# Retention rotation moved to another PSUM bank with alternating SBUF buffers, and the attention half of the mix split spread over four steps

A Trainium2 kernel in raw Bass, reviewed for correctness before it was run.

## The reference

~~~python
import math
import jax, jax.numpy as jnp
from jax import lax
import numpy as np
D_MODEL = 1024
BATCH = 1
SEQ = 512
DEPTH = 1
CHUNK = 64
MIX_WIDTH = D_MODEL
A_HEADS = 8
A_KV_HEADS = 2
A_HEAD_DIM = 64
A_WIDTH = A_HEADS * A_HEAD_DIM
WINDOW = 128
WINDOW_CHUNKS = max(1, round(WINDOW / CHUNK))
B_HEADS = 4
B_KEY_DIM = 128
B_VAL_DIM = 128
B_WIDTH = B_HEADS * B_VAL_DIM
ROPE_BASE = 10000.0
GN_EPS = 1e-5
REL_BUCKETS = 32
REL_MAX_DIST = 128
N_GROUPS = 4
EXPERTS_PER_GROUP = 4
N_EXPERTS = N_GROUPS * EXPERTS_PER_GROUP
TOP_K_IN_GROUP = 2
D_EXPERT = 512
RMS_EPS = 1e-6
IN_SPLITS = [A_WIDTH, A_KV_HEADS * A_HEAD_DIM, A_KV_HEADS * A_HEAD_DIM,
             B_HEADS * B_KEY_DIM, B_HEADS * B_KEY_DIM, B_WIDTH, B_WIDTH]
IN_COLS = sum(IN_SPLITS)
kernel_name = "hymba_swa_sink_retention_hier_moe"
def rms_norm(x, g):
    xf = x.astype(jnp.float32)
    y = xf * lax.rsqrt(jnp.mean(xf * xf, axis=-1, keepdims=True) + RMS_EPS)
    return (y * g.astype(jnp.float32)).astype(x.dtype)
def t5_bucket(rel):
    nb = REL_BUCKETS // 2
    max_exact = nb // 2
    ret = jnp.where(rel > 0, nb, 0)
    n = jnp.abs(rel)
    large = max_exact + (jnp.log(jnp.maximum(n, 1).astype(jnp.float32) / max_exact)
                         / math.log(REL_MAX_DIST / max_exact) * (nb - max_exact)).astype(jnp.int32)
    large = jnp.minimum(large, nb - 1)
    return ret + jnp.where(n < max_exact, n, large)
def band_chunks(t, n_prev):
    nC = t.shape[1]
    tp = jnp.pad(t, ((0, 0), (n_prev, 0), (0, 0), (0, 0), (0, 0)))
    return jnp.concatenate([tp[:, i:i + nC] for i in range(n_prev + 1)], axis=2)
def swa_gqa_sinks(q, k, v, sinks, rel_bias):
    B, S = q.shape[:2]
    nC = S // CHUNK
    G = A_HEADS // A_KV_HEADS
    n_prev = WINDOW_CHUNKS - 1
    L = WINDOW_CHUNKS * CHUNK
    qc = q.reshape(B, nC, CHUNK, A_KV_HEADS, G, A_HEAD_DIM)
    kb = band_chunks(k.reshape(B, nC, CHUNK, A_KV_HEADS, A_HEAD_DIM), n_prev)
    vb = band_chunks(v.reshape(B, nC, CHUNK, A_KV_HEADS, A_HEAD_DIM), n_prev)
    s = jnp.einsum('bcqhgd,bcshd->bchgqs', qc, kb) * (A_HEAD_DIM ** -0.5)
    i = jnp.arange(CHUNK)[:, None]
    j = jnp.arange(L)[None, :]
    bias = rel_bias.astype(jnp.float32)[t5_bucket(j - n_prev * CHUNK - i)]
    bias = bias.transpose(2, 0, 1).reshape(A_KV_HEADS, G, CHUNK, L)
    c = jnp.arange(nC)[:, None, None]
    valid = j[None] >= (n_prev - c) * CHUNK
    s = jnp.where(valid[None, :, None, None], s + bias, -1e30)
    sink = sinks.astype(jnp.float32).reshape(A_KV_HEADS, G)[None, None, :, :, None, None]
    m = jnp.maximum(jnp.max(s, axis=-1, keepdims=True), sink)
    p = jnp.exp(s - m)
    denom = jnp.sum(p, axis=-1, keepdims=True) + jnp.exp(sink - m)
    o = jnp.einsum('bchgqs,bcshd->bcqhgd', p / denom, vb)
    return o.reshape(B, S, A_WIDTH)
def rotary(t):
    S, D = t.shape[1], t.shape[-1]
    half = D // 2
    inv = ROPE_BASE ** (-jnp.arange(half, dtype=jnp.float32) / half)
    ang = jnp.arange(S, dtype=jnp.float32)[:, None] * inv[None]
    cos = jnp.cos(ang)[None, :, None]
    sin = jnp.sin(ang)[None, :, None]
    t1, t2 = t[..., :half], t[..., half:]
    return jnp.concatenate([t1 * cos - t2 * sin, t1 * sin + t2 * cos], axis=-1)
def chunkwise_retention(q, k, v):
    B, S = q.shape[:2]
    nC = S // CHUNK
    log_g = jnp.log(1.0 - 2.0 ** (-5.0 - jnp.arange(B_HEADS, dtype=jnp.float32)))
    n = jnp.arange(CHUNK, dtype=jnp.float32)
    d_intra = jnp.exp(log_g[:, None, None] * jnp.abs(n[:, None] - n[None, :]))
    q_dec = jnp.exp(log_g[None, :] * (n[:, None] + 1.0))
    k_dec = jnp.exp(log_g[None, :] * (CHUNK - 1.0 - n[:, None]))
    c_dec = jnp.exp(log_g * CHUNK)
    qc = q.reshape(B, nC, CHUNK, B_HEADS, B_KEY_DIM)
    kc = k.reshape(B, nC, CHUNK, B_HEADS, B_KEY_DIM)
    vc = v.reshape(B, nC, CHUNK, B_HEADS, B_VAL_DIM)
    sc = jnp.einsum('bcnhd,bcmhd->bchnm', qc, kc) * d_intra[None, None]
    intra = jnp.einsum('bchnm,bcmhe->bcnhe', sc, vc)
    def step(R, xs):
        q_i, k_i, v_i = xs
        out = jnp.einsum('bnhd,bhde->bnhe', q_i, R) * q_dec[None, :, :, None]
        R = R * c_dec[None, :, None, None] + jnp.einsum(
            'bmhd,bmhe->bhde', k_i * k_dec[None, :, :, None], v_i)
        return R, out
    R0 = jnp.zeros((B, B_HEADS, B_KEY_DIM, B_VAL_DIM), jnp.float32)
    xs = (qc.transpose(1, 0, 2, 3, 4), kc.transpose(1, 0, 2, 3, 4), vc.transpose(1, 0, 2, 3, 4))
    _, cross = lax.scan(step, R0, xs)
    return (intra + cross.transpose(1, 0, 2, 3, 4)).reshape(B, S, B_HEADS, B_VAL_DIM)
def head_group_norm(o, g):
    mu = jnp.mean(o, axis=-1, keepdims=True)
    var = jnp.mean(jnp.square(o - mu), axis=-1, keepdims=True)
    y = (o - mu) * lax.rsqrt(var + GN_EPS)
    return y.reshape(o.shape[0], o.shape[1], -1) * g.astype(jnp.float32)
def hierarchical_moe(h, rg_w, rg_b, re_w, re_b, w_gate, w_up, w_down):
    hf = h.astype(jnp.float32)
    p_group = jax.nn.softmax(hf @ rg_w.astype(jnp.float32) + rg_b.astype(jnp.float32), axis=-1)
    g_prob, g_idx = lax.top_k(p_group, 1)
    e_logits = (hf @ re_w.astype(jnp.float32) + re_b.astype(jnp.float32)).reshape(
        -1, N_GROUPS, EXPERTS_PER_GROUP)
    sel = jnp.take_along_axis(e_logits, g_idx[:, :, None], axis=1)[:, 0]
    top_p, top_i = lax.top_k(jax.nn.softmax(sel, axis=-1), TOP_K_IN_GROUP)
    w = g_prob * top_p / jnp.sum(top_p, axis=-1, keepdims=True)
    ids = g_idx * EXPERTS_PER_GROUP + top_i
    combine = jnp.einsum('tk,tke->te', w, jax.nn.one_hot(ids, N_EXPERTS, dtype=jnp.float32))
    out = jnp.zeros(hf.shape, jnp.float32)
    for e in range(N_EXPERTS):
        y = (jax.nn.silu(h @ w_gate[e]) * (h @ w_up[e])) @ w_down[e]
        out = out + combine[:, e:e + 1] * y.astype(jnp.float32)
    return out
def hybrid_layer(x, norm1_g, w_in, attn_sinks, rel_bias, ret_gn_g, w_out,
                 norm2_g, rg_w, rg_b, re_w, re_b, w_gate, w_up, w_down):
    B, S, _ = x.shape
    h = rms_norm(x, norm1_g)
    proj = (h @ w_in).astype(jnp.float32)
    qa, ka, va, qb, kb, vb, gb = jnp.split(proj, list(np.cumsum(IN_SPLITS)[:-1]), axis=-1)
    y_a = swa_gqa_sinks(qa.reshape(B, S, A_HEADS, A_HEAD_DIM),
                        ka.reshape(B, S, A_KV_HEADS, A_HEAD_DIM),
                        va.reshape(B, S, A_KV_HEADS, A_HEAD_DIM), attn_sinks, rel_bias)
    qr = rotary(qb.reshape(B, S, B_HEADS, B_KEY_DIM))
    kr = rotary(kb.reshape(B, S, B_HEADS, B_KEY_DIM)) * (B_KEY_DIM ** -0.5)
    o_b = chunkwise_retention(qr, kr, vb.reshape(B, S, B_HEADS, B_VAL_DIM))
    y_b = jax.nn.silu(gb) * head_group_norm(o_b, ret_gn_g)
    mix = jnp.concatenate([y_a, y_b], axis=-1).astype(x.dtype)
    x = x + (mix @ w_out).astype(x.dtype)
    h2 = rms_norm(x, norm2_g).reshape(B * S, -1)
    y = hierarchical_moe(h2, rg_w, rg_b, re_w, re_b, w_gate, w_up, w_down)
    return x + y.reshape(B, S, -1).astype(x.dtype)
def setup_inputs(seed: int = 0) -> dict:
    key = jax.random.key(seed)
    ks = jax.random.split(key, 17)
    f = jnp.float32
    nrm = lambda k, shape, s: jax.random.normal(k, shape, f) * s
    return {
        "x": nrm(ks[0], (BATCH, SEQ, D_MODEL), 1.0),
        "norm1_g": 1.0 + nrm(ks[1], (DEPTH, D_MODEL), 0.01),
        "w_in": nrm(ks[2], (DEPTH, D_MODEL, IN_COLS), D_MODEL ** -0.5),
        "attn_sinks": nrm(ks[3], (DEPTH, A_HEADS), 0.5),
        "rel_bias": nrm(ks[4], (REL_BUCKETS, A_HEADS), 0.5),
        "ret_gn_g": 1.0 + nrm(ks[5], (DEPTH, B_WIDTH), 0.01),
        "w_out": nrm(ks[6], (DEPTH, MIX_WIDTH, D_MODEL), MIX_WIDTH ** -0.5),
        "norm2_g": 1.0 + nrm(ks[7], (DEPTH, D_MODEL), 0.01),
        "router_group_w": nrm(ks[8], (DEPTH, D_MODEL, N_GROUPS), D_MODEL ** -0.5),
        "router_group_b": nrm(ks[9], (DEPTH, N_GROUPS), 0.01),
        "router_expert_w": nrm(ks[10], (DEPTH, D_MODEL, N_EXPERTS), D_MODEL ** -0.5),
        "router_expert_b": nrm(ks[11], (DEPTH, N_EXPERTS), 0.01),
        "w_gate": nrm(ks[12], (DEPTH, N_EXPERTS, D_MODEL, D_EXPERT), D_MODEL ** -0.5),
        "w_up": nrm(ks[13], (DEPTH, N_EXPERTS, D_MODEL, D_EXPERT), D_MODEL ** -0.5),
        "w_down": nrm(ks[14], (DEPTH, N_EXPERTS, D_EXPERT, D_MODEL), D_EXPERT ** -0.5),
        "final_norm_g": 1.0 + nrm(ks[15], (D_MODEL,), 0.01),
    }
def reference(x, norm1_g, w_in, attn_sinks, rel_bias, ret_gn_g, w_out, norm2_g,
              router_group_w, router_group_b, router_expert_w, router_expert_b,
              w_gate, w_up, w_down, final_norm_g):
    for l in range(DEPTH):
        x = hybrid_layer(x, norm1_g[l], w_in[l], attn_sinks[l], rel_bias, ret_gn_g[l],
                         w_out[l], norm2_g[l], router_group_w[l], router_group_b[l],
                         router_expert_w[l], router_expert_b[l], w_gate[l], w_up[l], w_down[l])
    return rms_norm(x, final_norm_g)
_drawn_inputs = setup_inputs
def setup_inputs(seed=0):
    import zlib
    import numpy as np
    out = dict(_drawn_inputs(seed))
    spreads = {}
    factors = {'norm1_g': 3.044,
     'attn_sinks': 64.0,
     'ret_gn_g': 5.344,
     'norm2_g': 4.455,
     'router_group_b': 36.768,
     'router_expert_b': 16.765,
     'final_norm_g': 32.846}
    for name, (base, spread) in spreads.items():
        noise = np.random.default_rng([zlib.crc32(name.encode()), seed]).standard_normal(out[name].shape)
        drawn = base * np.exp(spread * noise) if base else spread * noise
        out[name] = __import__('jax').numpy.asarray(drawn.astype(out[name].dtype))
    for name, factor in factors.items():
        out[name] = (out[name] * factor).astype(out[name].dtype)
    return out
~~~

## The kernel before

This version passed the check below.

Parts that the change does not touch are left out, as marked.

~~~python
from contextlib import ExitStack
import math
import numpy as np
import concourse.bass as bass
from concourse import mybir
P = 128
ALU = mybir.AluOpType
ACT = mybir.ActivationFunctionType
F32 = mybir.dt.float32
F32R = mybir.dt.float32r
I32 = mybir.dt.int32
BF16 = mybir.dt.bfloat16
AX_X = mybir.AxisListType.X
D = 1024
S = 512
T = S // P
KD = D // P
CHUNK = 64
A_HEADS, A_DIM = 8, 64
B_HEADS, B_DIM = 4, 128
N_GROUPS, PER_GROUP = 4, 4
E = N_GROUPS * PER_GROUP
F = 512
KF = F // P
N_LOGITS = N_GROUPS + E
RMS_EPS, GN_EPS = 1e-6, 1e-5
REL_BUCKETS, REL_MAX_DIST = 32, 128
REL_LEN = 320
REL_ZERO = 191
WIN = 3 * CHUNK
GRAN = 2048
SEG = 512
NA, NB, NO = 3, 8, 4
N1 = NA + NB + NO
RING1, RING2, SPLIT = 4, 12, 3
PER_E = 6
N2 = PER_E * E
UNITS = (S // P - 1) * E
QUARTER = P // 4
START_FILL = (2, 4, 5)
NO_ROW = 4096
C_IDENT, C_ORDER, C_SLOT, C_DESC, C_KEEP = 0, 128, 256, 320, 340
C_UPPER, C_COS, C_DECAY, C_BUCKET, C_END = 340, 468, 980, 2004, 2324
O_QA, O_KA, O_VA = 8192, 10240, 10752
O_QKB, O_VB, O_GB, O_MIX = 11264, 13312, 14336, 15360
O_BIAS, O_DECAY, O_ROT = 19456, 20992, 22016
O_P, O_PT = 22528, 23552
O_XG = 24576
O_SCM, O_TMP, O_COS, O_GN = 24576, 25856, 26368, 26880
O_GAIN = 26624
O_KS = O_SCM + 704
ARENA = 27648
STEPS = [(g, t) for g in range(1, N1 - 2) for t in range(T)] + [(g, t) for t in range(T) for g in (N1 - 2, N1 - 1)]
TURN_V_SLOT = 1
SCORE_SLOTS = tuple(range(0, 16, 2))
DENOM_SLOTS = tuple(range(2, 18, 2))
TURN_SLOTS = tuple(range(3, 19, 2))
VALUE_SLOTS = tuple(range(6, 22, 4))
ROTATE_SLOTS = (4, 5, 7, 9, 20, 22, 23, 25)
ROT_SLOTS = (5, 7, 9, 11, 22, 23, 25, 26)
ROT_BANKS = (4, 4, 4, 4, 5, 6, 5, 6)
RET_SCORE_SLOTS = (18, 20, 27, 29)
MASK_SLOTS = (18, 20, 27, 31)
RET_VALUE_SLOTS = (20, 22, 31, 32)
VALUE_BANKS = (6, 6, 6, 7)
EXP_SLOTS = tuple(range(1, 17, 2))
SILU_SLOT = 16
RET_BANKS = (7, 4, 7, 4)
MIX_A_SLOT, MIX_B_SLOT = 28, 35
TURN_X2_STEPS = ((N1 - 3, 1), (N1 - 3, 2), (N1 - 3, 3), (N1 - 2, 0), (N1 - 2, 1), (N1 - 2, 2), (N1 - 2, 3))
LOGIT_STEPS = ((N1 - 3, 2), (N1 - 3, 3), (N1 - 2, 0), (N1 - 1, 0), (N1 - 1, 1), (N1 - 1, 2), (N1 - 1, 3))
QK_LAST, VG_LAST = (4, 8), (6, 10)
SCM_OFF = (0, 512, 896, 1152)
TWO_PART_OUT = (NA + NB, NA + NB + 2)
PLACE_BANKS = (0, 6, 2, 4)
def log_gamma(h):
    return math.log(1.0 - 2.0 ** (-5.0 - h))
def split_value(g):
    return 4 * (g + 1) if g < N1 + 2 else 4 * (N1 + 2) + (g - N1 - 1)
def tile_value(g, t):
    return STEPS.index((g, t)) + 1 + T if g else t + 1
def used_value(g):
    return tile_value(g, T - 1) if g < N1 else 4 * N1 + (g - N1 + 1)
def w1_value(g):
    return 16 * sum(2 if NA <= h < NA + NB or h in TWO_PART_OUT else 1 for h in range(g % RING1, g + 1, RING1))
def probs_value(u):
    return u + 1 if u < 2 else 2 * u
def build(nc, x, norm1_g, w_in, attn_sinks, rel_bias, ret_gn_g, w_out, norm2_g, rg_w, rg_b, re_w, re_b,
          w_gate, w_up, w_down, final_g, table, out):
    ctx = ExitStack()
    with ctx:
# ... lines 92 to 97 left out
        def sem(name):
            return ctx.enter_context(nc.semaphore(name))
        def dram(name, shape, dt):
            return nc.dram_tensor(name, shape, dt, kind="Internal").ap()
# ... lines 102 to 124 left out
        ps = ctx.enter_context(nc.psum_tensor("ps", [P, 8, 512], F32))
        def region(o, n):
            return arena[:, o:o + n]
        ident = keep[:, C_IDENT:C_IDENT + P]
        order = keep[:, C_ORDER:C_ORDER + P]
        slot_base = keep[:, C_SLOT:C_SLOT + T * E]
        desc = keep[:, C_DESC:C_DESC + 4 * (N_GROUPS + 1)].rearrange("p (g e) -> p g e", e=4)
        qa_t = region(O_QA, 2048).rearrange("p (j s) -> p j s", j=4)
        ka_t = region(O_KA, 512)
        ka_s = region(O_KS, 512)
        va = region(O_VA, 512).rearrange("p (t c) -> p t c", t=T)
        qkb_t = region(O_QKB, 2048).rearrange("p (b s) -> p b s", b=4)
        vb = region(O_VB, 1024).rearrange("p (t c) -> p t c", t=T)
        gb = region(O_GB, 1024).rearrange("p (t c) -> p t c", t=T)
        mix = region(O_MIX, 4096).rearrange("p (t c) -> p t c", t=T)
        bias = region(O_BIAS, A_HEADS * WIN).rearrange("p (h j) -> p h j", h=A_HEADS)
        decay = region(O_DECAY, 1024).rearrange("p (h j) -> p h j", h=B_HEADS)
        rot = region(O_ROT, 512)
        rot_b = region(O_TMP, 512)
        v_t = region(O_ROT, 512)
        cos = region(O_COS, 256).rearrange("p (t c) -> p t c", t=T)
        sin = region(O_COS + 256, 256).rearrange("p (t c) -> p t c", t=T)
        gn_g = region(O_GN, 512)
        prob = [region(O_P, 1024).rearrange("p (i a j) -> p i a j", i=2, a=2),
                mix[:, 2:4, 512:1024].rearrange("p i (a j) -> p i a j", a=2)]
        bias_pairs = region(O_BIAS, A_HEADS * WIN).rearrange("p (i a j) -> p a i j", i=4, a=2)
        prob_t = [[region(O_PT, 512), region(O_PT + 512, 512)],
                  [region(O_MIX + b * D + 512, 512) for b in range(2)]]
        scm = region(O_SCM, 1280)
        bucket = region(O_SCM, REL_LEN)
        rel_w = region(O_SCM + REL_LEN, 8)
        rel_tab = region(O_SCM + REL_LEN + 8, REL_LEN)
        h_buf = [region(o, D) for o in (O_P, O_PT, O_QKB, O_QKB + D)]
        gain_rows = region(O_ROT, P)
        gain_cols = over[:, T * N_LOGITS:T * N_LOGITS + 2 * KD].bitcast(F32)
        gain1_col, gain2_col = gain_cols[:, 0:KD], gain_cols[:, KD:2 * KD]
# ... lines 161 to 164 left out
        x_rows = h2_buf
        sentinel = region(O_MIX, 256).bitcast(I32)
        upper = region(O_MIX + 256, P)
        zeros = region(O_MIX + 3 * D, 512)
        tokens = stat[:, 24:24 + 2 * T]
        half_sq, half_mean = stat[:, 28:28 + T], stat[:, 32:32 + T]
# ... lines 171 to 211 left out
        rw_in, rbias_in = sem("rw_in"), sem("rbias_in")
        rw_scaled = sem("rw_scaled")
        sinks_in, cos_in, rel_in, bias_in = sem("sinks_in"), sem("cos_in"), sem("rel_in"), sem("bias_in")
        gain_rows_in, gains_turned, gains_set = sem("gain_rows_in"), sem("gains_turned"), sem("gains_set")
        gain_in, keep_in, ident_in = sem("gain_in"), sem("keep_in"), sem("ident_in")
        w1_in = [sem(f"w1_in{s}") for s in range(RING1)]
        w2_in = [sem(f"w2_in{s}") for s in range(RING2)]
        hi_done, lo_done, mm_done = sem("hi_done"), sem("lo_done"), sem("mm_done")
        sq_done, root_done, h_ready, h_turned, h_hi, h_lo = (sem(n) for n in ("sq_done", "root_done", "h_ready", "h_turned", "h_hi", "h_lo"))
        qkv_copied, v_turned, va_copied = sem("qkv_copied"), sem("v_turned"), sem("va_copied")
        dve_step, act_step = sem("dve_step"), sem("act_step")
        rel_mm, rel_copied, rel_out, skew_out = sem("rel_mm"), sem("rel_copied"), sem("rel_out"), sem("skew_out")
        s_ready, logit_ready, exp_done, p_turned, pt_copied, o_ready, mix_a = (
            sem(n) for n in ("s_ready", "logit_ready", "exp_done", "p_turned", "pt_copied", "o_ready", "mix_a"))
        sink_exp, p_scaled, score_read = sem("sink_exp"), sem("p_scaled"), sem("score_read")
        rot_ready, rot_turned, rot_copied = sem("rot_ready"), sem("rot_turned"), sem("rot_copied")
        v_copied, gate_copied, silu_done, g_ready = (sem(n) for n in ("v_copied", "gate_copied", "silu_done", "g_ready"))
        rs_ready, scm_ready, ro_ready, mix_b = sem("rs_ready"), sem("scm_ready"), sem("ro_ready"), sem("mix_b")
        m_turned, m_hi, m_lo = sem("m_turned"), sem("m_hi"), sem("m_lo")
        x2_ready, eps_set, gn_var, gn_root = sem("x2_ready"), sem("eps_set"), sem("gn_var"), sem("gn_root")
        h2_ready, h2_out, x2_turned, x2_copied, lg_ready, half_done = (
            sem(n) for n in ("h2_ready", "h2_out0", "x2_turned", "x2_copied", "lg_ready", "half_done"))
        h2_out = [h2_out, sem("h2_out1")]
        gate_d, gate_e, pair_ready, rank_ready, slots_ready = (
            sem(n) for n in ("gate_d", "gate_e", "pair_ready", "rank_ready", "slots_ready"))
        counts_set, onehot_ready, lists_made, lists_ready = (
            sem(n) for n in ("counts_set", "onehot_ready", "lists_made", "lists_ready"))
        weights_set, weights_made, info_made = (sem(n) for n in ("weights_set", "weights_made", "info_made"))
        sent_set, sent_out, meta_set, meta_sent = (
# ... lines 241 to 260 left out
        def long_lists(eng, unit, first=None, after=None, otherwise=None):
# ... lines 262 to 278 left out
            if otherwise:
                with eng.Else():
                    otherwise()
        def raw(slot):
            return arena[:, slot * GRAN:(slot + 1) * GRAN]
        def slot1(g):
            return g % RING1
# ... lines 286 to 305 left out
        def _(sp):
            def load_x(t):
                sp.dma_start(res_t[:, t, :], x_v[t]).then_inc(x_in[t], 16)
            def load1(g):
# ... lines 310 to 318 left out
                elif g < NA + NB:
                    pair, part, half = (g - NA) // 4, (g - NA) // 2 % 2, (g - NA) % 2
                    c0 = 768 + 1024 * part + 256 * pair
                    src = w_in_v[:, 4 * half:4 * half + 4, :]
                    for i in range(2):
# ... lines 324 to 345 left out
            for g in range(2, N1):
                load1(g)
            def load_expert(kind, e, half, slot):
                w = {"g": w_gate_v, "u": w_up_v}
                src = (w_down_v[e][:, :, 512 * half:512 * half + 512] if kind == "d"
                       else w[kind][e][:, 4 * half:4 * half + 4, :])
                sp.dma_start(as_chunks(raw(slot)), src).then_inc(w2_in[slot], 16)
            def kind_of(s):
                return ("d", "u", "g")[(s // 2) % 3]
# ... lines 355 to 381 left out
            def load_unit(r, e, c):
                for half in range(2):
                    for i, w in enumerate((w_gate_v, w_up_v)):
                        sp.dma_start(as_chunks(raw(2 * i + half)), w[bass.ds(e, 1), :, 4 * half:4 * half + 4, :]
                                     .rearrange("e p k n -> (e p) k n")).then_inc(ov_w, 16)
# ... lines 387 to 399 left out
        def _(pool):
            for i, g in enumerate((norm1_g, norm2_g)):
                pool.dma_start(gain_rows[KD * i:KD * (i + 1), :], bass.AP(g.tensor, 0, [[P, KD], [1, P]])).then_inc(gain_rows_in, 16)
            pool.dma_start(bucket[0:REL_BUCKETS, :], table[0:REL_BUCKETS, C_BUCKET:C_END]).then_inc(rel_in, 16)
# ... lines 404 to 533 left out
        def _(act):
# ... lines 535 to 593 left out
            def softmax_exp(u):
                w0 = P if u < 2 else CHUNK
                act.wait_ge(logit_ready, u + 1)
                kv = u % 2
                for hh in range(4):
                    row = prob[kv][:, hh // 2, hh % 2, w0:]
                    nc.scalar.activation(row, row, ACT.Exp, bias=neg_max[kv][:, hh:hh + 1],
                                         accum_out=p_sum[kv][:, hh:hh + 1]).then_inc(exp_done, 1)
                nc.scalar.activation(sink_d[kv], sink_d[kv], ACT.Exp).then_inc(sink_exp, 1)
            def copy_prob_t(u):
                act.wait_ge(p_turned, u + 1)
                for b in range(1 if u < 2 else 0, 2):
                    nc.scalar.copy(prob_t[u % 2][b], ps[:, 6 + b, :]).then_inc(pt_copied, 1)
            def copy_rot(n):
                act.wait_ge(rot_turned, n + 1)
                nc.scalar.copy(qkb_t[:, :, n % T * P:(n % T + 1) * P],
                               ps[:, ROT_BANKS[n], :].rearrange("p (b s) -> p b s", b=4)).then_inc(rot_copied, 1)
            def mix_hi(part):
                if part == 0:
                    act.wait_ge(mm_done, tile_value(NA + NB - 2, T - 1))
                for t in range(T):
                    if part:
                        act.wait_ge(m_turned, t + 1)
                        rows = ps[:, 4 + t, :]
                    else:
                        act.wait_ge(mix_a, t + 1)
                        rows = mix[:, t, 0:512]
                    nc.scalar.activation(ht_hi[:, 4 * part:4 * part + 4, t * P:(t + 1) * P],
                                         rows.rearrange("p (k s) -> p k s", k=4), ACT.Copy).then_inc(m_hi, 1)
            def copy_x2(half, t):
                act.wait_ge(x2_turned, T * half + t + 1)
                if t >= 2:
                    act.wait_ge(lg_ready, T * half + t - 1)
                nc.scalar.copy(x2t[t % 2][:, 4 * half:4 * half + 4, :],
                               ps[:, 4 + t % 2, :].rearrange("p (k s) -> p k s", k=4)).then_inc(x2_copied, 1)
# ... lines 629 to 643 left out
            for g, t in STEPS:
# ... lines 645 to 656 left out
                    act.wait_ge(v_turned, 1)
                    nc.scalar.copy(region(O_VA, 512), ps[:, 7, :]).then_inc(va_copied, 1)
                if g in VG_LAST:
                    pair = VG_LAST.index(g)
                    act.wait_ge(mm_done, tile_value(g, t))
                    if pair and t == 0:
                        act.wait_ge(mix_b, 2)
                    nc.scalar.copy(vb[:, t, :], ps[:, t, 0:256]).then_inc(v_copied, 1)
                    if pair == 0:
                        nc.scalar.copy(gb[:, t, :], ps[:, t, 256:512]).then_inc(gate_copied, 1)
                    else:
                        nc.scalar.activation(gb[:, t, :], ps[:, t, 256:512], ACT.Silu).then_inc(silu_done, 1)
                if k in TURN_SLOTS:
                    copy_prob_t(TURN_SLOTS.index(k))
                if k == MIX_A_SLOT:
                    mix_hi(0)
                if k in ROT_SLOTS:
                    copy_rot(ROT_SLOTS.index(k))
                if k in EXP_SLOTS:
                    softmax_exp(EXP_SLOTS.index(k))
                if k == SILU_SLOT:
                    act.wait_ge(gate_copied, T)
                    nc.scalar.activation(region(O_GB, 1024), region(O_GB, 1024), ACT.Silu).then_inc(silu_done, T)
                if k in RET_VALUE_SLOTS:
                    act.wait_ge(gn_var, RET_VALUE_SLOTS.index(k) + 1)
                    nc.scalar.activation(gn_r, bn_mv[:, :, 1], ACT.Sqrt, bias=eps[:, 1:2]).then_inc(gn_root, 1)
                if k == MIX_B_SLOT:
                    mix_hi(1)
                if g == N1 - 3 and t:
                    if t >= 2:
# ... lines 687 to 789 left out
        def _(dve):
# ... lines 791 to 849 left out
                step_done(nc.vector.memset(bias[0:CHUNK, :, 2 * CHUNK:], -1e30))
                step_done(nc.vector.memset(bias[CHUNK:P, :, 0:CHUNK], -1e30))
            def softmax_logits(u):
                t, kv = u // 2, u % 2
                j0 = CHUNK if t == 0 else 0
                heads = slice(4 * kv, 4 * kv + 4)
                if u >= 2:
                    dve.wait_ge(p_turned, u - 1)
                dve.wait_ge(s_ready, u + 1)
                for half in range(2):
                    sc = ps[:, 4 + half, 0:2 * WIN].rearrange("p (h j) -> p h j", h=2)
                    ins = nc.vector.scalar_tensor_tensor(
                        prob[kv][:, :, half, CHUNK + j0:], sc[:, :, j0:], A_DIM ** -0.5,
                        bias_pairs[:, half, 2 * kv:2 * kv + 2, j0:], ALU.mult, ALU.add)
                    if half == 0:
                        ins.then_inc(score_read, 1)
                step_done(ins)
                top = neg_max[kv]
                step_done(nc.vector.tensor_reduce(top.rearrange("p (i a) -> p i a", a=2), prob[kv][:, :, :, CHUNK + j0:],
                                                  AX_X, ALU.max))
                step_done(nc.vector.tensor_tensor(top, top, sinks[:, heads], ALU.max))
                step_done(nc.vector.tensor_scalar(top, top, -1.0, None, ALU.mult))
                nc.vector.tensor_tensor(sink_d[kv], sinks[:, heads], top, ALU.add).then_inc(logit_ready, 1)
            def softmax_denom(u):
                dve.wait_ge(exp_done, 4 * (u + 1))
                dve.wait_ge(sink_exp, u + 1)
                kv, w0 = u % 2, P if u < 2 else CHUNK
                step_done(nc.vector.tensor_tensor(denom[kv], p_sum[kv], sink_d[kv], ALU.add))
                step_done(nc.vector.reciprocal(r_denom[kv], denom[kv]))
                rows = prob[kv][:, :, :, w0:]
                nc.vector.tensor_tensor(rows, rows, r_denom[kv].rearrange("p (i a) -> p i a", a=2).unsqueeze(3)
                                        .to_broadcast([P, 2, 2, 2 * P - w0]), ALU.mult).then_inc(p_scaled, 1)
            def attention_out(t):
                dve.wait_ge(o_ready, t + 1)
                if t == T - 1:
                    dve.wait_ge(y_zeroed, 16 * 2 * T)
                nc.vector.tensor_copy(mix[:, t, 0:512], ps[:, VALUE_BANKS[t], :]).then_inc(mix_a, 1)
            def rotate(n):
                t = n % T
                v = ps[:, t, :].rearrange("p (h a c) -> p h a c", a=2, c=B_DIM // 2)
                ra = rot.rearrange("p (h a c) -> p h a c", a=2, c=B_DIM // 2)
                rb = rot_b.rearrange("p (h a c) -> p h a c", a=2, c=B_DIM // 2)
                dve.wait_ge(mm_done, tile_value(QK_LAST[n // T], t))
                if n:
                    dve.wait_ge(rot_turned, n)
                cs = cos[:, t, :].unsqueeze(1).to_broadcast([P, 8, 64])
                sn = sin[:, t, :].unsqueeze(1).to_broadcast([P, 8, 64])
                v8 = ps[:, t, :].rearrange("p (h c) -> p h c", c=64)
                nc.vector.tensor_tensor(rot.rearrange("p (h c) -> p h c", c=64), v8, cs, ALU.mult)
                step_done(nc.vector.tensor_tensor(rot_b.rearrange("p (h c) -> p h c", c=64), v8, sn, ALU.mult))
                nc.vector.tensor_tensor(ra[:, :, 0, :], ra[:, :, 0, :], rb[:, :, 1, :], ALU.subtract)
                nc.vector.tensor_tensor(ra[:, :, 1, :], ra[:, :, 1, :], rb[:, :, 0, :], ALU.add).then_inc(rot_ready, 1)
            def retention_mask(i):
                gamma_p = math.exp(log_gamma(i) * P)
                dve.wait_ge(rs_ready, i + 1)
                if i:
                    dve.wait_ge(ro_ready, i)
                for kt in range(T):
                    bank, c0 = ((4, 0), (5, 0), (6, 0), (6, 256))[kt]
                    near = min(2, T - kt) * P
                    ins = nc.vector.tensor_tensor(scm[:, SCM_OFF[kt]:SCM_OFF[kt] + near], ps[:, bank, c0:c0 + near],
                                                  decay[:, i, 0:near], ALU.mult)
                    for far in range(2, T - kt):
# ... lines 913 to 917 left out
            def retention_out(i):
# ... lines 919 to 923 left out
                    ins = nc.vector.bn_stats(bn_raw[:, t, :], o[:, t, :])
                step_done(ins)
                for t in range(T):
                    ins = nc.vector.bn_aggr(bn_mv[:, t, :], bn_raw[:, t, :])
                ins.then_inc(gn_var, 1)
                dve.wait_ge(gn_root, i + 1)
                step_done(nc.vector.reciprocal(gn_r, gn_r))
                dst = mix[:, :, 512 + i * B_DIM:512 + (i + 1) * B_DIM]
                for t in range(T):
                    ins = nc.vector.tensor_scalar(dst[:, t, :], o[:, t, :], bn_mv[:, t, 0:1], gn_r[:, t:t + 1],
                                                  ALU.subtract, ALU.mult)
                step_done(ins)
                nc.vector.tensor_tensor(dst, dst, gb[:, :, (i % 2) * B_DIM:(i % 2 + 1) * B_DIM],
                                        ALU.mult).then_inc(mix_b, 1)
            def mix_lo(part):
                for t in range(T):
                    rows = ps[:, 4 + t, :] if part else mix[:, t, 0:512]
                    dve.wait_ge(m_hi, T * part + t + 1)
                    nc.vector.tensor_tensor(ht_lo[:, 4 * part:4 * part + 4, t * P:(t + 1) * P],
                                            rows.rearrange("p (k s) -> p k s", k=4),
                                            ht_hi[:, 4 * part:4 * part + 4, t * P:(t + 1) * P].bitcast(F32),
                                            ALU.subtract).then_inc(m_lo, 1)
            def norm2(t):
                inv_rms(T + t)
                if t == 0:
                    dve.wait_ge(gain_in, 16)
                if t >= 2:
                    dve.wait_ge(h2_out[t % 2], 16)
                nc.vector.scalar_tensor_tensor(h2_buf[t % 2], res_t[:, t, :], rms[:, T + t:T + t + 1], gain2,
                                               ALU.mult, ALU.mult).then_inc(h2_ready, 1)
            for g, t in STEPS:
# ... lines 955 to 958 left out
                                            ALU.mult).then_inc(rw_scaled, 1)
                    window_mask()
                    dve.wait_ge(sinks_in, 16)
                    dve.wait_ge(keep_in, 16)
                    dve.wait_ge(cos_in, 4 * 16)
                    nc.vector.tensor_copy(upper_b, upper).then_inc(counts_set, 1)
                    nc.vector.memset(ones_b, 1.0).then_inc(counts_set, 1)
                    dve.wait_ge(counts_set, 2)
                if k in DENOM_SLOTS:
                    softmax_denom(DENOM_SLOTS.index(k))
                if k in VALUE_SLOTS:
                    attention_out(VALUE_SLOTS.index(k))
                if k in SCORE_SLOTS:
                    softmax_logits(SCORE_SLOTS.index(k))
                if k in ROTATE_SLOTS:
                    rotate(ROTATE_SLOTS.index(k))
                if g in VG_LAST:
                    pair = VG_LAST.index(g)
                    if pair:
                        dve.wait_ge(silu_done, pair * T + t + 1)
                        nc.vector.tensor_tensor(gb[:, t, :], gb[:, t, :], gn_g[:, 256 * pair:256 * pair + 256],
                                                ALU.mult).then_inc(g_ready, 1)
                if k == SILU_SLOT + 1:
                    dve.wait_ge(silu_done, T)
                    nc.vector.tensor_tensor(gb, gb, gn_g[:, 0:256].unsqueeze(1).to_broadcast([P, T, 256]),
                                            ALU.mult).then_inc(g_ready, T)
                if k == MIX_A_SLOT:
                    mix_lo(0)
                if k in MASK_SLOTS:
                    retention_mask(MASK_SLOTS.index(k))
                if k in RET_VALUE_SLOTS:
                    retention_out(RET_VALUE_SLOTS.index(k))
                if k == MIX_B_SLOT:
                    mix_lo(1)
                    dve.wait_ge(meta_set, 3)
                    step_done(nc.vector.tensor_scalar(index_kt.rearrange("p (k t) f -> p k t f", k=2),
                                                      meta_rec[:, :, :, 0:2].rearrange("p t k f -> p k t f"),
                                                      -float(NO_ROW), None, ALU.add))
                    dve.wait_ge(rbias_in, 32)
                if g in (N1 - 3, N1 - 1):
                    cols = (g - N1 + 3) // 2
                    dve.wait_ge(mm_done, tile_value(g, t))
# ... lines 1001 to 1048 left out
            first_max(lg_2, top_2, eq_2, cm_2, hot_2, 4)
            for k, hot in enumerate((hot_1[:, :, 1:, :], hot_2)):
                ins = nc.vector.tensor_tensor(pair_hot[:, k, :].rearrange("p (t g j) -> p t g j", t=T, g=4), hot,
                                              g_hot.unsqueeze(3).to_broadcast([P, T, 4, 4]), ALU.mult)
# ... lines 1053 to 1087 left out
            step_done(nc.vector.tensor_tensor(weight_lo, r(612, 2 * T), weight_hi.bitcast(F32), ALU.subtract))
            for f, part in ((2, weight_hi), (3, weight_lo)):
                nc.vector.tensor_tensor(records[:, :, :, f], pair_kt,
                                        part.bitcast(F32).unsqueeze(2).to_broadcast([P, 2 * T, E]),
                                        ALU.mult).then_inc(weights_set, 1)
            rows_lo(0, 1)
# ... lines 1094 to 1211 left out
        def _(pe):
            def triple(dst, a_hi, a_lo, b_hi, b_lo, start, stop):
                nc.tensor.matmul(dst, a_hi, b_hi, start=start, stop=False)
                nc.tensor.matmul(dst, a_hi, b_lo, start=False, stop=False)
                return nc.tensor.matmul(dst, a_lo, b_hi, start=False, stop=stop)
            def turn(bank, blocks):
                for i, blk in enumerate(blocks):
                    ins = nc.tensor.transpose(ps[:, bank, i * P:(i + 1) * P], blk, ident)
                return ins
# ... lines 1221 to 1227 left out
            def turn_h(t, b):
                pe.wait_ge(h_ready, t + 1)
                if b:
                    pe.wait_ge(h_lo, t + 1)
                turn(4 + t, [h_buf[t][:, (4 * b + i) * P:(4 * b + i + 1) * P] for i in range(4)]).then_inc(h_turned, 1)
            def first_block(half, k):
                tok = slice(half * 2 * P, (half + 1) * 2 * P)
# ... lines 1235 to 1262 left out
            turn_h(0, 1)
            turn_h(1, 1)
            pe.wait_ge(h_lo, T)
            first_block(1, 0)
            first_block(1, 1)
            turn_h(2, 1)
            turn_h(3, 1)
            first_block(1, 2)
            first_block(1, 3)
            def scores(u):
                t, kv = u // 2, u % 2
                pe.wait_ge(qkv_copied, 8)
                if u:
                    pe.wait_ge(logit_ready, u)
                turned = sum(slot < SCORE_SLOTS[u] for slot in ROT_SLOTS[:T])
                if turned:
                    pe.wait_ge(rot_copied, turned)
                j0 = CHUNK if t == 0 else 0
                keys = slice(t * P - CHUNK + j0, (t + 1) * P)
                for hh in range(4):
                    a, c = hh % 2, (hh // 2) * WIN
                    rows = slice(a * A_DIM, (a + 1) * A_DIM)
                    ins = nc.tensor.matmul(ps[:, 4 + a, c + j0:c + WIN], qa_t[rows, 2 * kv + hh // 2, t * P:(t + 1) * P],
                                           (ka_t if a == kv else ka_s)[rows, keys], start=True, stop=True)
                ins.then_inc(s_ready, 1)
            def turn_v():
                pe.wait_ge(qkv_copied, 8)
                turn(7, [v_t[:, t * P:(t + 1) * P] for t in range(T)]).then_inc(v_turned, 1)
            def turn_prob(u):
                if u:
                    pe.wait_ge(pt_copied, probs_value(u - 1))
                if u >= 2:
                    pe.wait_ge(mix_a, u // 2)
                pe.wait_ge(p_scaled, u + 1)
                for b in range(1 if u < 2 else 0, 2):
                    ins = turn(6 + b, [prob[u % 2][:, hh // 2, hh % 2, b * P:(b + 1) * P] for hh in range(4)])
                ins.then_inc(p_turned, 1)
            def values(t):
                if t == 0:
                    pe.wait_ge(va_copied, 1)
                pe.wait_ge(pt_copied, probs_value(2 * t + 1))
                b0 = 1 if t == 0 else 0
                for b in range(b0, 2):
                    for kv in range(2):
                        rows = slice(kv * A_DIM, (kv + 1) * A_DIM)
                        ins = nc.tensor.matmul(ps[rows, VALUE_BANKS[t], :], va[:, t - 1 + b, rows], prob_t[kv][b],
                                               start=(b == b0), stop=(b == 1))
                ins.then_inc(o_ready, 1)
            def turn_rot(n):
                pe.wait_ge(rot_ready, n + 1)
                if n < T:
                    pe.wait_ge(score_read, SCORE_SLOTS.index(ROT_SLOTS[n] - 1) + 1)
                elif n < T + 2:
                    pe.wait_ge(scm_ready, 2)
                else:
                    pe.wait_ge(rot_copied, n - 1)
                turn(ROT_BANKS[n], [rot[:, i * P:(i + 1) * P] for i in range(4)]).then_inc(rot_turned, 1)
            def retention_scores(i):
                pe.wait_ge(rot_copied, T * (i // 2 + 1))
                if i:
                    pe.wait_ge(scm_ready, i)
                if i == 2:
                    pe.wait_ge(mix_b, 2)
                for kt in range(T):
                    bank, c0 = ((4, 0), (5, 0), (6, 0), (6, 256))[kt]
                    n = (T - kt) * P
                    ins = nc.tensor.matmul(ps[:, bank, c0:c0 + n], qkb_t[:, 2 + i % 2, kt * P:(kt + 1) * P],
                                           qkb_t[:, i % 2, kt * P:], start=True, stop=True)
                ins.then_inc(rs_ready, 1)
            def retention_values(i):
                pe.wait_ge(scm_ready, i + 1)
# ... lines 1334 to 1338 left out
                for t in range(T):
                    for kt in range(t + 1):
                        c = SCM_OFF[kt] + (t - kt) * P
                        ins = nc.tensor.matmul(ps[:, RET_BANKS[i], t * P:(t + 1) * P], scm[:, c:c + P],
                                               vb[:, kt, (i % 2) * B_DIM:(i % 2 + 1) * B_DIM], start=(kt == 0), stop=(kt == t))
                ins.then_inc(ro_ready, 1)
            def turn_mix():
                pe.wait_ge(mix_b, B_HEADS)
                for t in range(T):
                    turn(4 + t, [mix[:, t, 512 + i * P:512 + (i + 1) * P] for i in range(4)]).then_inc(m_turned, 1)
            def turn_x2(n):
                half, t = n // T, n % T
                pe.wait_ge(x2_ready, n + 1)
                if n >= 2:
                    pe.wait_ge(x2_copied, n - 1)
                turn(4 + t % 2, [res_t[:, t, (4 * half + i) * P:(4 * half + i + 1) * P] for i in range(4)]
                     ).then_inc(x2_turned, 1)
            def logits(n):
# ... lines 1357 to 1405 left out
            for g, t in STEPS:
# ... lines 1407 to 1410 left out
                if k in VALUE_SLOTS:
                    values(VALUE_SLOTS.index(k))
                if k in TURN_SLOTS:
                    turn_prob(TURN_SLOTS.index(k))
                if k in SCORE_SLOTS:
                    scores(SCORE_SLOTS.index(k))
                if k in RET_VALUE_SLOTS:
                    retention_values(RET_VALUE_SLOTS.index(k))
                if k in RET_SCORE_SLOTS:
                    retention_scores(RET_SCORE_SLOTS.index(k))
                if k in ROT_SLOTS:
                    turn_rot(ROT_SLOTS.index(k))
                if k == MIX_B_SLOT:
                    turn_mix()
                if (g, t) in TURN_X2_STEPS:
                    turn_x2(TURN_X2_STEPS.index((g, t)))
                if (g, t) in LOGIT_STEPS:
                    logits(LOGIT_STEPS.index((g, t)))
            pe.wait_ge(lo_done, split_value(N1))
            keep_clock(4, 0)
# ... lines 1431 to 1453 left out
            def turn_rows(b, in_wait, bank_wait):
                pe.wait_ge(rows_in[b], in_wait)
                pe.wait_ge(x_lo, bank_wait)
                for a in range(2):
                    turn(4 + a, [x_rows[b][:, (4 * a + i) * P:(4 * a + i + 1) * P] for i in range(4)]
                         ).then_inc(x_turned, 1)
            def product(bank, acts, k0, n, n12, start, stop):
# ... lines 1461 to 1466 left out
            def turn_hid():
                turn(6, [hid[:, i * P:(i + 1) * P] for i in range(4)]).then_inc(hid_turned, 1)
            def step(b, e, first=False, last_two=False):
                n = e * PER_E + 2
# ... lines 1471 to 1502 left out
            for a in range(2):
                turn(4 + a, [x_rows[0][:, (4 * a + i) * P:(4 * a + i + 1) * P] for i in range(4)]).then_inc(x_turned, 1)
            pe.wait_ge(weights_set, 2)
            list_fields(3, 2).then_inc(weights_made, 1)
# ... lines 1507 to 1517 left out
            def multiply_unit(r, e, c):
                pe.wait_ge(ov_rows, c * 16 + 16)
                for a in range(2):
                    ins = turn(4 + a, [x_rows[0][:, (4 * a + i) * P:(4 * a + i + 1) * P] for i in range(4)])
                ins.then_inc(ov_pe, 1)
                pe.wait_ge(ov_act, c * 4 + 1)
# ... lines 1524 to 1529 left out
                pe.wait_ge(ov_dve, c + 1)
                turn(6, [hid[:, i * P:(i + 1) * P] for i in range(4)]).then_inc(ov_pe, 1)
                pe.wait_ge(ov_act, c * 4 + 3)
                for i in range(2):
# ... lines 1534 to 1536 left out
                ins.then_inc(ov_pe, 1)
            def place(i, t, part, a, start, stop):
                return nc.tensor.matmul(ps[:, PLACE_BANKS[t] + a, :], pick[i][:, t, :],
                                        last_y[i][part][:, a * 512:(a + 1) * 512], start=start, stop=stop)
            def place_last():
                pe.wait_ge(pick_ready, 2)
                pe.wait_ge(last_lo, 2)
                def place_rows(i, tiles):
                    for t in tiles:
                        for part in range(2):
                            for a in range(2):
                                ins = place(i, t, part, a, i == 0 and part == 0, i == 1 and part == 1 and t < T - 1)
                        if i == 1 and t < T - 1:
                            ins.then_inc(placed, 1)
# ... lines 1551 to 1563 left out
_NAMES = ["x", "norm1_g", "w_in", "attn_sinks", "rel_bias", "ret_gn_g", "w_out", "norm2_g", "router_group_w",
          "router_group_b", "router_expert_w", "router_expert_b", "w_gate", "w_up", "w_down", "final_norm_g"]
def constant_table():
# ... lines 1567 to 1572 left out
    tab[:, C_SLOT:C_SLOT + T * E] = np.tile(np.arange(E), T)
    tab[:, C_DESC:C_DESC + 4 * (N_GROUPS + 1)] = np.tile(np.arange(4, 0, -1), N_GROUPS + 1)
    half = B_DIM // 2
    inv = np.power(f(10000.0), -np.arange(half, dtype=f) / f(half))
    ang = np.arange(S, dtype=f)[:, None] * inv[None]
    for i, v in enumerate((np.cos(ang), np.sin(ang))):
        tab[:, C_COS + 256 * i:C_COS + 256 * (i + 1)] = v.reshape(T, P, half).transpose(1, 0, 2).reshape(P, T * half)
    key, query = n[:, None], np.arange(2 * P)[None, :]
    same_chunk = key // CHUNK == query // CHUNK
    dist = query - key
    for h in range(B_HEADS):
        d = np.where(same_chunk | (query // CHUNK > key // CHUNK), np.exp(log_gamma(h) * np.abs(dist)), 0.0)
        tab[:, C_DECAY + 256 * h:C_DECAY + 256 * (h + 1)] = d * B_DIM ** -0.5
    rel = np.arange(REL_LEN) - REL_ZERO
    nb = REL_BUCKETS // 2
# ... lines 1588 to 1594 left out
def kernel(**inputs):
# ... lines 1596 to 1602 left out
    for name, a in arrays.items():
        args.append(nc.dram_tensor(name, a.shape, mybir.dt.from_np(a.dtype), kind="ExternalInput").ap())
    out = nc.dram_tensor("result", (1, S, D), F32, kind="ExternalOutput").ap()
# ... lines 1606 to 1609 left out
~~~

## The change

The change takes the first four rotary transposes out of bank 4, so that attention scores no longer wait for a rotation to be copied out. They now use bank 7 in the gaps between probability transposes, and the rotated rows alternate between the old buffer and a still unused part of `mix`, so the Vector engine can run ahead of the transposes. The hi/lo split of the attention half of `mix` is also done one tile per step over slots 28 to 31, in place of four tiles at slot 28.

~~~diff
--- before.py
+++ after.py
@@ -55,19 +55,19 @@
 SCORE_SLOTS = tuple(range(0, 16, 2))
 DENOM_SLOTS = tuple(range(2, 18, 2))
 TURN_SLOTS = tuple(range(3, 19, 2))
 VALUE_SLOTS = tuple(range(6, 22, 4))
-ROTATE_SLOTS = (4, 5, 7, 9, 20, 22, 23, 25)
-ROT_SLOTS = (5, 7, 9, 11, 22, 23, 25, 26)
-ROT_BANKS = (4, 4, 4, 4, 5, 6, 5, 6)
+ROTATE_SLOTS = (5, 7, 7, 9, 20, 22, 23, 25)
+ROT_SLOTS = (6, 8, 10, 12, 22, 23, 25, 26)
+ROT_BANKS = (7, 7, 7, 7, 5, 6, 5, 6)
 RET_SCORE_SLOTS = (18, 20, 27, 29)
 MASK_SLOTS = (18, 20, 27, 31)
 RET_VALUE_SLOTS = (20, 22, 31, 32)
 VALUE_BANKS = (6, 6, 6, 7)
 EXP_SLOTS = tuple(range(1, 17, 2))
 SILU_SLOT = 16
 RET_BANKS = (7, 4, 7, 4)
-MIX_A_SLOT, MIX_B_SLOT = 28, 35
+MIX_A_SLOTS, MIX_B_SLOT = (28, 29, 30, 31), 35
 TURN_X2_STEPS = ((N1 - 3, 1), (N1 - 3, 2), (N1 - 3, 3), (N1 - 2, 0), (N1 - 2, 1), (N1 - 2, 2), (N1 - 2, 3))
 LOGIT_STEPS = ((N1 - 3, 2), (N1 - 3, 3), (N1 - 2, 0), (N1 - 1, 0), (N1 - 1, 1), (N1 - 1, 2), (N1 - 1, 3))
 QK_LAST, VG_LAST = (4, 8), (6, 10)
 SCM_OFF = (0, 512, 896, 1152)
@@ -138,9 +138,9 @@
         gb = region(O_GB, 1024).rearrange("p (t c) -> p t c", t=T)
         mix = region(O_MIX, 4096).rearrange("p (t c) -> p t c", t=T)
         bias = region(O_BIAS, A_HEADS * WIN).rearrange("p (h j) -> p h j", h=A_HEADS)
         decay = region(O_DECAY, 1024).rearrange("p (h j) -> p h j", h=B_HEADS)
-        rot = region(O_ROT, 512)
+        rot = [region(O_ROT, 512), region(O_MIX + 2 * D, 512)]
         rot_b = region(O_TMP, 512)
         v_t = region(O_ROT, 512)
         cos = region(O_COS, 256).rearrange("p (t c) -> p t c", t=T)
         sin = region(O_COS + 256, 256).rearrange("p (t c) -> p t c", t=T)
@@ -222,9 +222,9 @@
         dve_step, act_step = sem("dve_step"), sem("act_step")
         rel_mm, rel_copied, rel_out, skew_out = sem("rel_mm"), sem("rel_copied"), sem("rel_out"), sem("skew_out")
         s_ready, logit_ready, exp_done, p_turned, pt_copied, o_ready, mix_a = (
             sem(n) for n in ("s_ready", "logit_ready", "exp_done", "p_turned", "pt_copied", "o_ready", "mix_a"))
-        sink_exp, p_scaled, score_read = sem("sink_exp"), sem("p_scaled"), sem("score_read")
+        sink_exp, p_scaled = sem("sink_exp"), sem("p_scaled")
         rot_ready, rot_turned, rot_copied = sem("rot_ready"), sem("rot_turned"), sem("rot_copied")
         v_copied, gate_copied, silu_done, g_ready = (sem(n) for n in ("v_copied", "gate_copied", "silu_done", "g_ready"))
         rs_ready, scm_ready, ro_ready, mix_b = sem("rs_ready"), sem("scm_ready"), sem("ro_ready"), sem("mix_b")
         m_turned, m_hi, m_lo = sem("m_turned"), sem("m_hi"), sem("m_lo")
@@ -607,12 +607,12 @@
             def copy_rot(n):
                 act.wait_ge(rot_turned, n + 1)
                 nc.scalar.copy(qkb_t[:, :, n % T * P:(n % T + 1) * P],
                                ps[:, ROT_BANKS[n], :].rearrange("p (b s) -> p b s", b=4)).then_inc(rot_copied, 1)
-            def mix_hi(part):
+            def mix_hi(part, tiles=range(T)):
                 if part == 0:
                     act.wait_ge(mm_done, tile_value(NA + NB - 2, T - 1))
-                for t in range(T):
+                for t in tiles:
                     if part:
                         act.wait_ge(m_turned, t + 1)
                         rows = ps[:, 4 + t, :]
                     else:
@@ -667,10 +667,10 @@
                     else:
                         nc.scalar.activation(gb[:, t, :], ps[:, t, 256:512], ACT.Silu).then_inc(silu_done, 1)
                 if k in TURN_SLOTS:
                     copy_prob_t(TURN_SLOTS.index(k))
-                if k == MIX_A_SLOT:
-                    mix_hi(0)
+                if k in MIX_A_SLOTS:
+                    mix_hi(0, [t])
                 if k in ROT_SLOTS:
                     copy_rot(ROT_SLOTS.index(k))
                 if k in EXP_SLOTS:
                     softmax_exp(EXP_SLOTS.index(k))
@@ -860,10 +860,8 @@
                     sc = ps[:, 4 + half, 0:2 * WIN].rearrange("p (h j) -> p h j", h=2)
                     ins = nc.vector.scalar_tensor_tensor(
                         prob[kv][:, :, half, CHUNK + j0:], sc[:, :, j0:], A_DIM ** -0.5,
                         bias_pairs[:, half, 2 * kv:2 * kv + 2, j0:], ALU.mult, ALU.add)
-                    if half == 0:
-                        ins.then_inc(score_read, 1)
                 step_done(ins)
                 top = neg_max[kv]
                 step_done(nc.vector.tensor_reduce(top.rearrange("p (i a) -> p i a", a=2), prob[kv][:, :, :, CHUNK + j0:],
                                                   AX_X, ALU.max))
@@ -886,17 +884,18 @@
                 nc.vector.tensor_copy(mix[:, t, 0:512], ps[:, VALUE_BANKS[t], :]).then_inc(mix_a, 1)
             def rotate(n):
                 t = n % T
                 v = ps[:, t, :].rearrange("p (h a c) -> p h a c", a=2, c=B_DIM // 2)
-                ra = rot.rearrange("p (h a c) -> p h a c", a=2, c=B_DIM // 2)
+                own = rot[n % 2 if n < T else 0]
+                ra = own.rearrange("p (h a c) -> p h a c", a=2, c=B_DIM // 2)
                 rb = rot_b.rearrange("p (h a c) -> p h a c", a=2, c=B_DIM // 2)
                 dve.wait_ge(mm_done, tile_value(QK_LAST[n // T], t))
-                if n:
-                    dve.wait_ge(rot_turned, n)
+                if n >= 2:
+                    dve.wait_ge(rot_turned, n if n >= T else n - 1)
                 cs = cos[:, t, :].unsqueeze(1).to_broadcast([P, 8, 64])
                 sn = sin[:, t, :].unsqueeze(1).to_broadcast([P, 8, 64])
                 v8 = ps[:, t, :].rearrange("p (h c) -> p h c", c=64)
-                nc.vector.tensor_tensor(rot.rearrange("p (h c) -> p h c", c=64), v8, cs, ALU.mult)
+                nc.vector.tensor_tensor(own.rearrange("p (h c) -> p h c", c=64), v8, cs, ALU.mult)
                 step_done(nc.vector.tensor_tensor(rot_b.rearrange("p (h c) -> p h c", c=64), v8, sn, ALU.mult))
                 nc.vector.tensor_tensor(ra[:, :, 0, :], ra[:, :, 0, :], rb[:, :, 1, :], ALU.subtract)
                 nc.vector.tensor_tensor(ra[:, :, 1, :], ra[:, :, 1, :], rb[:, :, 0, :], ALU.add).then_inc(rot_ready, 1)
             def retention_mask(i):
@@ -934,10 +933,10 @@
                                                   ALU.subtract, ALU.mult)
                 step_done(ins)
                 nc.vector.tensor_tensor(dst, dst, gb[:, :, (i % 2) * B_DIM:(i % 2 + 1) * B_DIM],
                                         ALU.mult).then_inc(mix_b, 1)
-            def mix_lo(part):
-                for t in range(T):
+            def mix_lo(part, tiles=range(T)):
+                for t in tiles:
                     rows = ps[:, 4 + t, :] if part else mix[:, t, 0:512]
                     dve.wait_ge(m_hi, T * part + t + 1)
                     nc.vector.tensor_tensor(ht_lo[:, 4 * part:4 * part + 4, t * P:(t + 1) * P],
                                             rows.rearrange("p (k s) -> p k s", k=4),
@@ -969,10 +968,11 @@
                 if k in VALUE_SLOTS:
                     attention_out(VALUE_SLOTS.index(k))
                 if k in SCORE_SLOTS:
                     softmax_logits(SCORE_SLOTS.index(k))
-                if k in ROTATE_SLOTS:
-                    rotate(ROTATE_SLOTS.index(k))
+                for n, slot in enumerate(ROTATE_SLOTS):
+                    if slot == k:
+                        rotate(n)
                 if g in VG_LAST:
                     pair = VG_LAST.index(g)
                     if pair:
                         dve.wait_ge(silu_done, pair * T + t + 1)
@@ -981,10 +981,10 @@
                 if k == SILU_SLOT + 1:
                     dve.wait_ge(silu_done, T)
                     nc.vector.tensor_tensor(gb, gb, gn_g[:, 0:256].unsqueeze(1).to_broadcast([P, T, 256]),
                                             ALU.mult).then_inc(g_ready, T)
-                if k == MIX_A_SLOT:
-                    mix_lo(0)
+                if k in MIX_A_SLOTS:
+                    mix_lo(0, [t])
                 if k in MASK_SLOTS:
                     retention_mask(MASK_SLOTS.index(k))
                 if k in RET_VALUE_SLOTS:
                     retention_out(RET_VALUE_SLOTS.index(k))
@@ -1273,11 +1273,8 @@
                 t, kv = u // 2, u % 2
                 pe.wait_ge(qkv_copied, 8)
                 if u:
                     pe.wait_ge(logit_ready, u)
-                turned = sum(slot < SCORE_SLOTS[u] for slot in ROT_SLOTS[:T])
-                if turned:
-                    pe.wait_ge(rot_copied, turned)
                 j0 = CHUNK if t == 0 else 0
                 keys = slice(t * P - CHUNK + j0, (t + 1) * P)
                 for hh in range(4):
                     a, c = hh % 2, (hh // 2) * WIN
@@ -1292,8 +1289,11 @@
                 if u:
                     pe.wait_ge(pt_copied, probs_value(u - 1))
                 if u >= 2:
                     pe.wait_ge(mix_a, u // 2)
+                turned = sum(slot < TURN_SLOTS[u] for slot in ROT_SLOTS[:T])
+                if turned:
+                    pe.wait_ge(rot_copied, turned)
                 pe.wait_ge(p_scaled, u + 1)
                 for b in range(1 if u < 2 else 0, 2):
                     ins = turn(6 + b, [prob[u % 2][:, hh // 2, hh % 2, b * P:(b + 1) * P] for hh in range(4)])
                 ins.then_inc(p_turned, 1)
@@ -1310,14 +1310,15 @@
                 ins.then_inc(o_ready, 1)
             def turn_rot(n):
                 pe.wait_ge(rot_ready, n + 1)
                 if n < T:
-                    pe.wait_ge(score_read, SCORE_SLOTS.index(ROT_SLOTS[n] - 1) + 1)
+                    pe.wait_ge(pt_copied, probs_value(TURN_SLOTS.index(ROT_SLOTS[n] - 1)))
                 elif n < T + 2:
                     pe.wait_ge(scm_ready, 2)
                 else:
                     pe.wait_ge(rot_copied, n - 1)
-                turn(ROT_BANKS[n], [rot[:, i * P:(i + 1) * P] for i in range(4)]).then_inc(rot_turned, 1)
+                own = rot[n % 2 if n < T else 0]
+                turn(ROT_BANKS[n], [own[:, i * P:(i + 1) * P] for i in range(4)]).then_inc(rot_turned, 1)
             def retention_scores(i):
                 pe.wait_ge(rot_copied, T * (i // 2 + 1))
                 if i:
                     pe.wait_ge(scm_ready, i)
~~~

## The check

The check is the build for the chip, then a run in the instruction-level simulator with its race detector on. The run must end, and the outputs must be finite and agree with the reference within bounds. The ways it can end:

A. it passes
B. a data race: two accesses to the same memory (SBUF, PSUM or DRAM) that nothing orders, a PSUM bank conflict among them
C. a semaphore race: a wait that different increments can meet, or an increment or clear that is not ordered with a wait and can change what the wait sees
D. deadlock or hang: instructions wait on each other for ever, whether the build finds the cycle, the simulator stops, or the run times out
E. NaN or inf turns up in an output or on the way
F. wrong values: finite, but they differ from the reference by more than the check allows
G. a read of memory that was never written or still holds another tile's data, or an access out of bounds
H. the build refuses the kernel: no space, an operand or instruction that the hardware rules do not allow, or a check of the builder such as low-precision accumulation
I. the chip stops the program with an error

## The review, before the run

The slots fit k = (g - NA)·T + t: QK_LAST 4 gives k = 4..7, and VG_LAST 10 gives 28..31. The step headers are not shown, so this is inferred.

**Bank 7.** The transposes fall as follows.
- `turn_prob` u = 1..5 runs at k = 5, 7, 9, 11, 13. `turn_rot` n = 0..3 runs at 6, 8, 10, 12.
- `turn_rot` waits `probs_value(TURN_SLOTS.index(ROT_SLOTS[n] - 1))`. The indices are 1..4, so the values are 2, 4, 6, 8.
- ACT's cumulative `pt_copied` after u = 0..4 is 1, 2, 4, 6, 8. Each wait therefore means that the preceding probability copy has left bank 7.
- In the other direction, `turned` in `turn_prob` is 0, 0, 1, 2, 3, 4 for u = 0..5 and then stays 4. Each rotation is copied before the bank is overwritten.
- `values(3)` first uses bank 7 for values at k = 18, after `pt_copied` 14. `values(0..2)` stay in bank 6.
- No accumulation group is open in bank 7 when a transpose clears its bits. Safe.

**Bank 4.** From slot 0 up to `retention_scores(0)`, scores are its only user now. `pe.wait_ge(logit_ready, u)` covers the earlier reads, so dropping `score_read` and the old `rot_copied` wait is sound. `retention_scores(0)` still waits `rot_copied` 4. PE has by then passed `p_scaled` 8, which follows the last logits read.

**`rot[0]` / `rot[1]`.**
- `rotate(2)` waits `rot_turned` 1 and `rotate(3)` waits 2, which are exactly the earlier readers of those buffers. `rotate(4)` waits 4.
- `turn_rot` picks the same parity as `rotate`.
- `v_t` shares `rot[0]`. `rotate(0)` waits a matmul that PE issued after `turn_v`.

**`rot[1]` inside `mix`.**
- It is `mix[:, 2, 0:512]`. `prob[1]` uses columns 512 and up of rows 2 and 3, `prob_t[1]` the same columns of rows 0 and 1, `zeros` row 3, and sentinel/upper row 0. There is no overlap.
- `attention_out(2)` overwrites it at k = 14 after `o_ready` 3. PE signals that after `turn_rot(3)` at k = 12. Safe.

**Progress.**
- DVE k = 7 needs matmul (4,2) and `turn_rot(0)`, both from PE k = 6.
- DVE k = 9 needs `turn_rot(1)` from PE k = 8. That needs `rot_ready` 2 (DVE k = 7) and `pt_copied` 4 (ACT k = 7).
- PE k = 7 needs `p_scaled` 3 and `mix_a` 1 from DVE k = 6, and `rot_copied` 1 from ACT k = 6.
- The pattern repeats through k = 13, and no wait looks forward. The duplicated slot 7 is handled by the `enumerate` loop; `.index` would have skipped n = 2.

**Mix split.**
- Slots 28..31 have t = 0..3, so `mix_hi(0, [t])` and `mix_lo(0, [t])` still count `m_hi` and `m_lo` in order.
- `mm_done` for group 9 still guards `ht_hi` chunks 0..3, and group 10 reads chunks 4..7.
- At k = 31 the split precedes `retention_mask(3)` and `retention_out(2)`, so group 11 can start.

**Least trusted place: `rot_b`.** It stays single. `rotate(1)` and `rotate(2)` now run back to back at k = 7.
- The last op of `rotate(1)` reads `rb[:, :, 0, :]`, and the second op of `rotate(2)` rewrites `rot_b`. Neither the `rot_turned` 1 wait nor the `mm_done` wait proves that the read has finished.
- This is write-after-read on one engine, with the first multiply of `rotate(2)` in between.
- The Trainium skill's VectorE page warns of stale same-engine read-after-write. That is not this case: in-order streaming takes the earlier operands before the later write. The read-after-write pairs inside `rotate` still have `step_done`.
- A detector that demanded a semaphore here too would report it.
- `rotate(0)` and `rotate(1)` are separated by the `step_done` waits at k = 6.

**Other.** Arithmetic, shapes and dtypes are unchanged, and both `rot` buffers are fully written before they are read. Unshown code that still names `MIX_A_SLOT`, `score_read` or `rot` as a single region would break the build, but nothing shown suggests it.

Chances: A 66%, B 20%, C 2%, D 5%, E 1%, F 2%, G 2%, H 2%, I 0%.

Forecast: A

## The result

The version failed with a data race.

~~~text
RaceCondition: Single-core race (core 0)
WRITE(arena_55) without proper synchronization with prior op READ(arena_55) which is DVE instruction #99, but this WRITE is only synchronized with DVE instructions through #98.
Prior Instruction I-2016 : DVE TensorTensor wait:S[dve_step]>=32 out=[dt.float32@arena_55_set+17408:[[27648, 128], [128, 4], [1, 64]]] in=[dt.float32@arena_55_set+17408:[[27648, 128], [128, 4], [1, 64]], dt.float32@arena_55_set+25920:[[27648, 128], [128, 4], [1, 64]]] op=AluOpType.subtract 
Current Instruction I-2021 : DVE TensorTensor out=[dt.float32@arena_55_set+25856:[[27648, 128], [1, 512]]] in=[dt.float32@ps_set+1024:[[4096, 128], [1, 512]], dt.float32@arena_55_set+26752:[[27648, 128], [0, 8], [1, 64]]] op=AluOpType.mult  update:S[dve_step]++1
~~~

## The repair

A later version passed the same check. Against the failing version:

~~~diff
--- before.py
+++ after.py
@@ -883,18 +883,20 @@
                     dve.wait_ge(y_zeroed, 16 * 2 * T)
                 nc.vector.tensor_copy(mix[:, t, 0:512], ps[:, VALUE_BANKS[t], :]).then_inc(mix_a, 1)
             def rotate(n):
                 t = n % T
                 v = ps[:, t, :].rearrange("p (h a c) -> p h a c", a=2, c=B_DIM // 2)
                 own = rot[n % 2 if n < T else 0]
                 ra = own.rearrange("p (h a c) -> p h a c", a=2, c=B_DIM // 2)
                 rb = rot_b.rearrange("p (h a c) -> p h a c", a=2, c=B_DIM // 2)
                 dve.wait_ge(mm_done, tile_value(QK_LAST[n // T], t))
+                if n:
+                    dve.wait_ge(rot_ready, n)
                 if n >= 2:
                     dve.wait_ge(rot_turned, n if n >= T else n - 1)
                 cs = cos[:, t, :].unsqueeze(1).to_broadcast([P, 8, 64])
                 sn = sin[:, t, :].unsqueeze(1).to_broadcast([P, 8, 64])
                 v8 = ps[:, t, :].rearrange("p (h c) -> p h c", c=64)
                 nc.vector.tensor_tensor(own.rearrange("p (h c) -> p h c", c=64), v8, cs, ALU.mult)
                 step_done(nc.vector.tensor_tensor(rot_b.rearrange("p (h c) -> p h c", c=64), v8, sn, ALU.mult))
                 nc.vector.tensor_tensor(ra[:, :, 0, :], ra[:, :, 0, :], rb[:, :, 1, :], ALU.subtract)
                 nc.vector.tensor_tensor(ra[:, :, 1, :], ra[:, :, 1, :], rb[:, :, 0, :], ALU.add).then_inc(rot_ready, 1)
~~~

## Why

**The fault.** The change gives `rot` two buffers but leaves `rot_b` single. It also weakens the wait that had guarded both:

`if n >= 2:`
`    dve.wait_ge(rot_turned, n if n >= T else n - 1)`

Before the change the line was `dve.wait_ge(rot_turned, n)` for every n above 0. `turn_rot(n - 1)` waits `pe.wait_ge(rot_ready, n + 1)` with its own index, so it starts only after `rotate(n - 1)` has finished its last add. Waiting for `rot_turned` n therefore also proved that `rotate(n - 1)` had finished reading `rot_b`. At n = 2 and 3 the relaxed wait proves this only for `rotate(n - 2)`, and at n = 1 there is no such wait left. That is right for `rot[n % 2]` and one trip short for `rot_b`.

**Which trips collide.** The addresses in the message settle this.
- The prior instruction writes at 17408 = 15360 + 2·1024, which is `rot[1]`. It reads at 25920 = 25856 + 64, which is `rb[:, :, 1, :]`. So it is the subtract of an odd trip below T: n = 1 or 3.
- The current instruction writes 512 columns at 25856, all of `rot_b`. It reads `ps` at 1024, which is bank 2, and `sin` at 26368 + 256 + 2·64 = 26752. So t = 2, and n = 2 or 6.
- `rotate(6)` waits `rot_turned` 6, which covers all earlier trips. That leaves `rotate(1)` followed by `rotate(2)`.

**Why only that pair.** `ROTATE_SLOTS = (5, 7, 7, 9, ...)` puts both in slot 7, back to back on DVE.
- Between `rotate(0)` and `rotate(1)`, slot 6 runs `softmax_denom` and `softmax_logits` with their `step_done` calls. Slot 8 does the same between `rotate(2)` and `rotate(3)`.
- Inside slot 7, `rotate(2)` waits only for `mm_done` and `rot_turned` 1. `rot_turned` 1 carries `rot_ready` 1, which is `rotate(0)`. The transpose that carries `rot_ready` 2 is `turn_rot(1)`, in slot 8.
- The newest DVE point known complete is thus `rotate(1)`'s sin multiply, the last one under `step_done`. This fits "through #98", with the subtract as #99. The add of `rotate(1)`, which reads the other half of `rot_b`, is just as unordered; the message names only the subtract.

**The repair.** Two lines:

`if n:`
`    dve.wait_ge(rot_ready, n)`

`rot_ready` rises by one on the last add of each `rotate`, so at trip n exactly n increments lie earlier in DVE's own stream. The wait can be met without another engine, so it adds no cycle. At n = 2 it holds both multiplies until `rotate(1)`'s add has completed, and the in-order subtract before it. It supplies the missing order itself, so it cures the race as the check defines it. It also keeps the gain of the double buffer, because DVE still does not wait for PE's transpose of the previous trip.

The wait does its work only at n = 2. At n = 1 and 3 the `step_done` waits already cover the pair, and for n of 4 and above `rot_turned` n does.

The bank 7 transposes, the moved `rot_copied` wait, the place of `rot[1]` in `mix` and the split over `MIX_A_SLOTS` have nothing to do with it. The repair leaves them alone and the later version passes.

**Not settled.** The body of `step_done` is left out; its effect is inferred from `wait:S[dve_step]>=32` on the subtract. No run shows whether the failing version's values would have been wrong.

## On a chip

Probably only the checker objects, though nothing shown measures this write-after-read. The Trainium skill's page "VectorE: DVE Perf Modes" measures stale data for same-engine reads after writes with no semaphore, and says that one intervening VectorE op removes it; here the first multiply of `rotate(2)` stands between the last read of `rot_b` and the write. The same page says that an op that is not held may start before the pipe empties, so program order alone is no stated guarantee.

## The review in hindsight

The review named the cause and chose another letter. It pointed at `rot_b` as the least trusted place, with `rotate(1)` and `rotate(2)` back to back at k = 7, and found that "Neither the `rot_turned` 1 wait nor the `mm_done` wait proves that the read has finished." That is the race the tool reported.

The step that went wrong came next: "That is not this case: in-order streaming takes the earlier operands before the later write." This answers whether the chip would read wrong data, while the question was whether a race detector finds the two accesses ordered. The claim was also not supported by the page it leaned on, which measures read-after-write and is silent on the reverse. The review even wrote that "A detector that demanded a semaphore here too would report it", and still gave B only 20%.

The code offered a further hint. The old `dve.wait_ge(rot_turned, n)` had ordered `rot_b` through `rot_ready`, so the version that passed never ran this pair without a semaphore, and its pass was no evidence that the detector would accept it. The review itself relied on `step_done` waits to separate `rotate(0)` from `rotate(1)`; the same demand at k = 7 finds nothing.

Its checks of bank 7, bank 4, both `rot` buffers and the mix split agree with the later pass.

## What to carry to other kernels

When one buffer is doubled and a wait is relaxed to match, list everything else the old wait ordered, above all scratch that stayed single. Here `rot_turned` n had also covered `rot_b`. Under this race detector, program order on DVE did not order a write after an earlier read: a semaphore wait or an explicit drain had to cover the read. When two trips are moved into the same slot, check that the waits which used to lie between them are still there.
